# A change to a kernel

A Trainium2 kernel in raw Bass. Each change is traced through the code before it is run; then its result is given, and at the end why.

## The inputs

From the reference program:

~~~python
D_MODEL = 1024
BATCH = 1
SEQ = 2048
DEPTH = 1
HEAD_DIM = 64
MIX_WIDTH = D_MODEL
RWKV_WIDTH = MIX_WIDTH // 2
ATTN_WIDTH = MIX_WIDTH - RWKV_WIDTH
RWKV_HEADS = RWKV_WIDTH // HEAD_DIM
ATTN_Q_HEADS = ATTN_WIDTH // HEAD_DIM
ATTN_KV_HEADS = 2
ATTN_GROUP = ATTN_Q_HEADS // ATTN_KV_HEADS
DECAY_LORA = 64
ICLR_LORA = 64
GATE_LORA = 128
N_DIRS = 2
WINDOW = 128
BLOCK = 128
REL_BUCKETS = 32
REL_MAX_DIST = 128
D_FF = ((8 * D_MODEL // 3 + 127) // 128) * 128
CONV_WIDTH = 3
NORM_EPS = 1e-6
LNX_EPS = 64e-5
RWKV_SPLITS = [RWKV_WIDTH, 2 * RWKV_WIDTH, 3 * RWKV_WIDTH,
               3 * RWKV_WIDTH + DECAY_LORA, 3 * RWKV_WIDTH + DECAY_LORA + ICLR_LORA]
RWKV_COLS = 3 * RWKV_WIDTH + DECAY_LORA + ICLR_LORA + GATE_LORA
KV_COLS = ATTN_KV_HEADS * HEAD_DIM
ATTN_COLS = ATTN_WIDTH + 2 * KV_COLS
N_IN = RWKV_COLS + ATTN_COLS
kernel_name = "hybrid_rwkv7_swa_convglu_encoder"
_drawn_inputs = setup_inputs
def setup_inputs(seed: int = 0) -> dict:
    key = jax.random.key(seed)
    ks = jax.random.split(key, 26)
    L, C = DEPTH, RWKV_WIDTH
    nrm = lambda k, shape, s: jax.random.normal(k, shape, jnp.float32) * s
    return {
        "x": nrm(ks[0], (BATCH, SEQ, D_MODEL), 1.0),
        "g_mix": 1.0 + nrm(ks[1], (L, D_MODEL), 0.02),
        "w_in": nrm(ks[2], (L, D_MODEL, N_IN), D_MODEL ** -0.5),
        "mu_prev": jax.random.uniform(ks[3], (L, RWKV_COLS), jnp.float32, 0.0, 0.5),
        "mu_next": jax.random.uniform(ks[4], (L, RWKV_COLS), jnp.float32, 0.0, 0.5),
        "w0": jax.random.uniform(ks[5], (L, N_DIRS, C), jnp.float32, -6.5, -1.0),
        "w2": nrm(ks[6], (L, N_DIRS, DECAY_LORA, C), 0.1),
        "a0": nrm(ks[7], (L, N_DIRS, C), 0.3),
        "a2": nrm(ks[8], (L, N_DIRS, ICLR_LORA, C), 0.5 * ICLR_LORA ** -0.5),
        "g2": nrm(ks[9], (L, GATE_LORA, C), GATE_LORA ** -0.5),
        "k_k": 0.85 + nrm(ks[10], (L, C), 0.05),
        "k_a": 1.0 + nrm(ks[11], (L, C), 0.05),
        "r_k": nrm(ks[12], (L, RWKV_HEADS, HEAD_DIM), 0.1),
        "lnx_w": 1.0 + nrm(ks[13], (L, C), 0.02),
        "lnx_b": nrm(ks[14], (L, C), 0.01),
        "q_gain": 1.0 + nrm(ks[15], (L, HEAD_DIM), 0.02),
        "k_gain": 1.0 + nrm(ks[16], (L, HEAD_DIM), 0.02),
        "rel_bias": nrm(ks[17], (REL_BUCKETS, ATTN_Q_HEADS), 0.3),
        "sink": nrm(ks[18], (L, ATTN_Q_HEADS), 0.5),
        "w_out": nrm(ks[19], (L, MIX_WIDTH, D_MODEL), MIX_WIDTH ** -0.5),
        "g_ffn": 1.0 + nrm(ks[20], (L, D_MODEL), 0.02),
        "w_up": nrm(ks[21], (L, D_MODEL, 2 * D_FF), D_MODEL ** -0.5),
        "conv_w": nrm(ks[22], (L, CONV_WIDTH, 2 * D_FF), CONV_WIDTH ** -0.5),
        "conv_b": nrm(ks[23], (L, 2 * D_FF), 0.01),
        "w_down": nrm(ks[24], (L, D_FF, D_MODEL), D_FF ** -0.5),
    }
def setup_inputs(seed=0):
    import zlib
    import numpy as np
    out = dict(_drawn_inputs(seed))
    spreads = {}
    factors = {'g_mix': 3.504,
     'w2': 4.276,
     'lnx_w': 28.062,
     'lnx_b': 60.821,
     'q_gain': 8.0,
     'k_gain': 8.0,
     'rel_bias': 7.87,
     'sink': 8.0,
     'g_ffn': 12.647,
     'conv_b': 24.917}
    for name, (base, spread) in spreads.items():
        noise = np.random.default_rng([zlib.crc32(name.encode()), seed]).standard_normal(out[name].shape)
        drawn = base * np.exp(spread * noise) if base else spread * noise
        out[name] = __import__('jax').numpy.asarray(drawn.astype(out[name].dtype))
    for name, factor in factors.items():
        out[name] = (out[name] * factor).astype(out[name].dtype)
    return out
~~~

## The kernel

This version passes the check below. Parts that the changes do not touch are left out, as marked.

~~~python
from contextlib import ExitStack
import numpy as np
import concourse.bass as bass
from concourse import mybir
ALU = mybir.AluOpType
ACT = mybir.ActivationFunctionType
AX_X = mybir.AxisListType.X
F32 = mybir.dt.float32
F32R = mybir.dt.float32r
P = 128
T = 2048
DM = 1024
# ... lines 13 to 15 left out
HD = 64
# ... lines 17 to 20 left out
L = 64
NCH = T // L
# ... lines 23 to 32 left out
def columns_at(widths):
    at, out = 0, {}
    for name, n in widths.items():
        out[name] = (at, at + n)
        at += n
    return out, at
# ... lines 39 to 59 left out
def semaphores(nc, ctx, phase, names):
    return {n: ctx.enter_context(nc.semaphore(f"{phase}_{n}")) for n in names}
# ... lines 62 to 64 left out
def norm_programs(K, S, x, loaded, gain, sq, inv, scaled, p_ss, hi, lo):
    at = lambda t, k, n: t[:, k, n * NT:(n + 1) * NT]
    def act_program(act):
# ... lines 68 to 83 left out
        for n in range(TN):
            for k in range(KD):
# ... lines 86 to 91 left out
                K.nc.scalar.copy(at(hi, k, n), scaled[:, k % 2]).then_inc(S["high"], 1)
# ... lines 93 to 100 left out
    def dve_program(dve):
        def low(g):
            k, n = g % KD, g // KD
            dve.wait_ge(S["high"], g + 1)
            K.nc.vector.tensor_tensor(at(lo, k, n), scaled[:, k % 2], at(hi, k, n).bitcast(F32),
# ... lines 106 to 131 left out
        S = semaphores(nc, ctx, "start", ["const_in", "rb_in", "x_in0", "x_in1", "x_in2", "x_in3", "ones_set",
                                          "bias_row", "bias_copied", "bias_out"] + NORM_SEMAPHORES)
# ... lines 134 to 188 left out
def attn_project_block(nc, K):
    with ExitStack() as ctx:
        sb = lambda n, s, t=F32: ctx.enter_context(nc.sbuf_tensor("attn_project_" + n, s, t))
        ps = lambda n, s: ctx.enter_context(nc.psum_tensor("attn_project_" + n, s, F32))
        S = semaphores(nc, ctx, "attn_project", ["w_in", "w_hi", "w_lo", "projected", "squared", "copied",
                                                 "summed", "rooted", "inverted", "normed", "turned",
                                                 "v_copied"])
# ... lines 196 to 206 left out
        with nc.Block() as block:
# ... lines 208 to 214 left out
            def _(pe):
# ... lines 216 to 221 left out
                def turn_v(n):
# ... lines 223 to 225 left out
                    for t in range(NT // P):
                        mm = pe.transpose(p_v[:, n % 2, t], raw[:, n % 2, t * P:(t + 1) * P], K.const("ident"))
                    mm.then_inc(S["turned"], 1)
                for m in range(QK + 1):
                    for n in range(TN):
# ... lines 231 to 235 left out
                        toks = slice(n * NT, (n + 1) * NT)
                        for k in range(KD):
                            if n == 0:
                                pe.wait_ge(S["w_lo"], m * KD + k + 1)
                            mm = product(pe, p_proj[:, g % 2], w_hi[:, k], w_lo[:, k], K.h_hi[:, k, toks],
                                         K.h_lo[:, k, toks], k == 0, k == KD - 1)
                            if n == TN - 1 or k == KD - 1:
                                mm.then_inc(S["projected"], 1)
# ... lines 244 to 308 left out
def attention_block(nc, K):
    HH = AH // 2
    with ExitStack() as ctx:
        sb = lambda n, s: ctx.enter_context(nc.sbuf_tensor("attention_" + n, s, F32))
        ps = lambda n, s: ctx.enter_context(nc.psum_tensor("attention_" + n, s, F32))
        S = semaphores(nc, ctx, "attention", [
            "bias_in", "q_zeroed", "sink_neg", "scored", "biased", "max", "neg_max", "exped", "turned",
            "turned_copied", "weighed", "out_turned", "out_copied", "out_saved"]
            + [f"{n}{j}" for j in range(2) for n in ("q_staged", "sink_sub", "sink_exp", "den", "den_inv", "normed")])
# ... lines 318 to 345 left out
        with nc.Block() as block:
            @block.sync
            def _(sp):
                rows = K.bias_rows
                for h in range(AH):
                    src = bass.AP(rows.tensor, h * P * 512 + 127, [[511, P], [1, 3 * P]])
# ... lines 352 to 360 left out
            def _(pe):
# ... lines 362 to 369 left out
                def turn(b, h):
# ... lines 371 to 373 left out
                    for c in range(lo // P, hi // P):
                        mm = pe.transpose(p_t[:, h % 2, c * P:(c + 1) * P],
                                          s_sb[:, h % 4, c * P:(c + 1) * P], ident)
                    mm.then_inc(S["turned"], 1)
                def weigh(b, h):
# ... lines 379 to 383 left out
                    for c in range(lo // P, hi // P):
                        v = K.v_tok[:, bass.ds(b - 1 + c, 1), :].rearrange("p a d -> p (a d)")
                        mm = pe.matmul(p_o[:, j, h % HH, :], prob_t[:, h % 2, c, :], v,
                                       start=(c == lo // P), stop=(c == hi // P - 1))
                    mm.then_inc(S["weighed"], 1)
                def turn_out(b):
# ... lines 390 to 392 left out
                    for u in range(RU):
                        mm = pe.transpose(p_ot[:, u, :],
                                          o_sb[:, 2 * u:2 * u + 2, :].rearrange("p a d -> p (a d)"), ident)
                    mm.then_inc(S["out_turned"], 1)
# ... lines 397 to 408 left out
            def _(act):
                act.wait_ge(S["q_zeroed"], 1)
                def stage(b, j):
                    rows = slice(HD * j, HD * j + HD)
                    wait(act, "scored", b * AH - AH + HH * j + HH)
                    nc.scalar.activation(q_heads[rows, HH * j:HH * j + HH, :],
                                         K.qk[rows, 0:HH, bass.ds(b * P, P)], ACT.Copy,
# ... lines 416 to 422 left out
                def sink_exp(b, j):
                    half = slice(HH * j, HH * j + HH)
# ... lines 425 to 460 left out
            def _(dve):
# ... lines 462 to 465 left out
                def sink_sub(b, j):
                    half = slice(HH * j, HH * j + HH)
# ... lines 468 to 471 left out
                def norm(b, j):
                    half = slice(HH * j, HH * j + HH)
# ... lines 474 to 512 left out
def rwkv_project_block(nc, K):
    RKV = 3 * RU
    with ExitStack() as ctx:
        sb = lambda n, s, t=F32: ctx.enter_context(nc.sbuf_tensor("rwkv_project_" + n, s, t))
        S = semaphores(nc, ctx, "rwkv_project", ["padded", "keep_a", "keep_set", "w_in", "w_hi", "w_lo"]
                       + [f"{n}{b}" for b in range(2)
                          for n in ("projected", "copied", "mixed0", "mixed1", "mixed2", "stored")]
                       + ["lora_copied"])
# ... lines 521 to 526 left out
        p_proj = ctx.enter_context(nc.psum_tensor("p_rwkv", [P, 2, TN, NT], F32))
# ... lines 528 to 530 left out
        with nc.Block() as block:
# ... lines 532 to 558 left out
            def _(pe):
                def tile(g, b, first, last):
                    pe.wait_ge(S["w_lo"], g * 2 + b + 1)
                    for n in range(TN):
                        if not first:
                            pe.wait_ge(S[f"copied{b}"], (g - 1) * TN + n + 1)
                        toks = slice(n * NT, (n + 1) * NT)
                        for k in range(KD):
                            mm = product(pe, p_proj[:, b, n], w_hi[:, b, k], w_lo[:, b, k],
                                         K.h_hi[:, k, toks], K.h_lo[:, k, toks], k == 0, k == KD - 1)
                        mm.then_inc(S[f"projected{b}"], 1)
# ... lines 570 to 630 left out
def gates_block(nc, K):
    CN = NT // L
    with ExitStack() as ctx:
# ... lines 634 to 637 left out
        S = semaphores(nc, ctx, "gates", by_pe + by_act
                       + ["kk", "kn", "w_in", "k_in0", "k_in1", "saved0", "saved1"])
# ... lines 640 to 654 left out
        with nc.Block() as block:
# ... lines 656 to 678 left out
            def _(pe):
                prime(pe, [S["lora"], S["ss"]])
                pe.wait_ge(S["w_in"], 16)
                def body(n, b, i):
                    for u in range(RU):
# ... lines 684 to 688 left out
                        if u == 0:
                            done(pe, "sq", n)
                            free(pe, "log", n)
                            for v in range(RU):
                                mm = pe.matmul(p_ss[:, v], K.const("heads_ones"), sq[:, v], start=True,
                                               stop=True)
                            mm.then_inc(S["ss"], 1)
                over(pe, body)
            @block.scalar
            def _(act):
                act.dma_start(lora[:, :, :], K.d["lora"]).then_inc(S["w_in"], 16)
                act.sem_inc(S["sig"], 4)
                prime(act, [S[n] for n in by_act if n != "sig"])
                def body(n, b, i):
                    done(act, "kk", n)
                    free(act, "ss", n)
                    nc.scalar.activation(sq[:, :, :], kk[:, b], ACT.Square).then_inc(S["sq"], 1)
                    act.wait_ge(S[f"saved{b}"], i * 48 + 16)
                    for u in range(RU):
                        for j in range(4):
                            act.wait_ge(S["lora"], n * 4 * RU + u * 4 + j + 2)
                            to = out[:, b, :, RU * (j + j // 2) + u, :]
                            nc.scalar.activation(to, by_chunk(p_lora[:, j]), ACT.Sigmoid,
                                                 bias=K.vec("a0" if j % 2 else "w0",
                                                            (j // 2) * RU + u)).then_inc(S["sig"], 1)
                    act.preload_act_table_set("natural_log_exp_and_others")
                    done(act, "ss", n)
                    act.wait_ge(S["kn"], n + 2)
                    nc.scalar.activation(inv[:, :, :], p_ss[:, :, :], ACT.Ln, bias=K.vec("tiny")).then_inc(
                        S["log"], 1)
                    done(act, "log", n)
                    nc.scalar.activation(inv[:, :, :], inv[:, :, :], ACT.Exp, scale=-0.5).then_inc(
                        S["inv"], 1)
                over(act, body)
            @block.gpsimd
            def _(pool):
                prime(pool, [S["kk"]])
                def body(n, b, i):
                    pool.wait_ge(S[f"k_in{b}"], i * 16 + 16)
                    free(pool, "kn", n)
                    free(pool, "sq", n)
                    for u in range(RU):
                        op = nc.gpsimd.tensor_tensor(
                            by_chunk(kk[:, b, u]), keys[:, b, :, u, :],
                            K.vec("k_k", u).unsqueeze(2).to_broadcast([P, CN, L]), ALU.mult)
                    op.then_inc(S["kk"], 1)
                over(pool, body)
            @block.vector
            def _(dve):
                dve.sem_inc(S["kn"], 2)
                def body(n, b, i):
                    dve.wait_ge(S[f"saved{b}"], i * 48 + 16)
                    done(dve, "kk", n)
                    done(dve, "inv", n)
                    for u in range(RU):
                        op = nc.vector.tensor_tensor(out[:, b, :, 2 * RU + u, :], by_chunk(kk[:, b, u]),
                                                     by_chunk(inv[:, u]), ALU.mult)
                    op.then_inc(S["kn"], 1)
                over(dve, body)
        end_phase(nc, S)
def recurrence_block(nc, K):
    NL = len(LEVELS)
    ND = NL - 1
    NDT = NL - 2
    LAST = NCH - 1
    with ExitStack() as ctx:
        def sb(n, *s):
            return [ctx.enter_context(nc.sbuf_tensor(f"rec_{n}{d}", [P, *s], F32)) for d in range(2)]
        def sems(*names):
            return {n: [ctx.enter_context(nc.semaphore(f"rec_{n}{d}")) for d in range(2)] for n in names}
        dma = sems("rkv_in")
        by_pe = sems("ab", "ak", "a", "vbd", "bt", "kt", "p", "dm", "dtm", "x", "z", "u", "h", "y")
        by_dve = sems("scan", "a_t", "r_t", "b_bd", "k_bd", "dec_live", "rb", "d0", "d1", "rk", "akb", "bb",
                      "dt0", "dt1", "dup", "dtup", "uc", "h1", "h2", "y_add")
        by_act = sems("dec", "grow", "v_bd", "a_bd", "r_bd", "asb", "vb", "kb", "pb", "xs", "zs")
        by_pool = sems("b1", "t1", "t2", "kd", "ct")
        S = {**dma, **by_pe, **by_dve, **by_act, **by_pool}
        init = ctx.enter_context(nc.semaphore("rec_init"))
        INIT = 14 + 16
        rkv = sb("rkv", 3 * RU, L)
        gat = sb("gat", 3 * RU, L)
        csum = sb("csum", RU, L)
        dec = sb("dec", RU, L + 1)
        grow = sb("grow", RU, L)
        b1 = sb("b1", RU, L)
        kd = sb("kd", RU, L)
        ar = sb("ar", RU, 2 * L)
        a_bd = sb("a_bd", RU, P)
        b_bd = sb("b_bd", RU, P)
        k_bd = sb("k_bd", RU, P)
        v_bd = sb("v_bd", RU, P)
        r_bd = sb("r_bd", RU, P)
        dec_live = sb("dec_live", RU)
        a_low = sb("a_low", RU, P)
        rb_bd = sb("rb_bd", RU, P)
        rk_bd = sb("rk_bd", RU, P)
        ak_bd = sb("ak_bd", RU, P)
        D = sb("D", RU, P)
        DT = sb("DT", RU, P)
        ct = sb("ct", NL, RU, P)
        vtok_bd = sb("vtok_bd", RU, P)
        btok_bd = sb("btok_bd", RU, P)
        ktok_bd = sb("ktok_bd", RU, P)
        pb = sb("pb", RU, P)
        xs = sb("xs", RU, P)
        us = sb("us", RU, P)
        H = sb("H", RU, P)
        mask_at, mask_cols = columns_at(MASK_COLS)
        masks = ctx.enter_context(nc.sbuf_tensor("rec_masks", [P, mask_cols], F32))
        mask_of = lambda n: masks[:, mask_at[n][0]:mask_at[n][1]]
        one_less_ka = ctx.enter_context(nc.sbuf_tensor("rec_oka", [P, RU], F32))
        bank = [[ctx.enter_context(nc.psum_tensor(f"rec_bank{j}{d}", [P, RU, P], F32)) for j in range(4)]
                for d in range(2)]
        turn = lambda ap, d: ap[:, :, ::-1] if d else ap
        over_units = lambda m: m.unsqueeze(1).to_broadcast([P, RU, m.shape[-1]])
        over_time = lambda v: v.unsqueeze(2).to_broadcast([P, RU, L])
        twice = lambda x: x.unsqueeze(2).to_broadcast([P, RU, 2, L])
        blocks2 = lambda m: m.rearrange("p (a t) -> p a t", a=2).unsqueeze(1).to_broadcast([P, RU, 2, L])
        halves2 = lambda x: x.rearrange("p u (a t) -> p u a t", a=2)
        R_, K_, V_ = (slice(RU * j, RU * j + RU) for j in range(3))
        group = lambda d, name: slice(RU * (GATES.index(name) - 2 * d), RU * (GATES.index(name) - 2 * d) + RU)
        decay_of = lambda d: gat[d][:, group(d, f"decay{d}")]
        iclr_of = lambda d: gat[d][:, group(d, f"iclr{d}")]
        kk_of = lambda d: gat[d][:, group(d, "kk")]
        HALVES = [(slice(64 * h, 64 * h + 64), slice(64 * h, 64 * h + 64)) for h in range(2)]
        def tokens(c, d):
            if d == 0:
                return bass.ds(c * L, L)
            return bass.ds((NCH - 1 - c) * L if isinstance(c, int) else c * -L + (NCH - 1) * L, L)
        def done(eng, name, d, c, j=0, per=1):
            eng.wait_ge(S[name][d], c * per + j + 2)
        def free(eng, name, d, c, j=0, per=1):
            eng.wait_ge(S[name][d], c * per + j + 1)
        def start_transpose(eng, tt, d, c):
            done(eng, "asb", d, c)
            eng.wait_ge(S["dm"][d], c * ND + 1)
            tt(DT[d][:, :, :], a_low[d][:, :, :], over_units(mask_of("pair_low2")), ALU.mult).then_inc(
                S["dt0"][d], 1)
            done(eng, "dt0", d, c)
            tt(DT[d][:, :, :], DT[d][:, :, :], over_units(K.const("ident")), ALU.add).then_inc(
                S["dt1"][d], 1)
        def chunks(eng, prep0, main):
            prep0(0)
            with eng.Fori(0, LAST) as c:
                main(c, True)
            main(LAST, False)
        with nc.Block() as block:
            @block.sync
            def _(sp):
                rkv_dram = K.rkv.rearrange("c p m t -> p c (m t)")
                gat_dram = K.gates.rearrange("c p m t -> p c (m t)")
                def load(c):
                    for d in range(2):
                        for n in ("v_bd", "scan", "kd", "b1", "r_t", "a_t"):
                            free(sp, n, d, c)
                        at = c if d == 0 else (NCH - 1 - c if isinstance(c, int) else c * -1 + (NCH - 1))
                        sp.dma_start(rkv[d][:, :, :].rearrange("p m t -> p (m t)"),
                                     rkv_dram[:, bass.ds(at, 1), :]).then_inc(S["rkv_in"][d], 16)
                        sp.dma_start(gat[d][:, :, :].rearrange("p m t -> p (m t)"),
                                     gat_dram[:, bass.ds(at, 1), 2 * d * RU * L:(2 * d + 3) * RU * L]).then_inc(
                            S["rkv_in"][d], 16)
                sp.dma_start(masks[:, :], K.d["masks"]).then_inc(init, 16)
                load(0)
                with sp.Fori(0, LAST) as c:
                    load(c + 1)
            @block.tensor
            def _(pe):
                for n in by_pe:
# ... lines 857 to 865 stand in the diff
                        mm = pe.transpose(to[:, u], x[:, u], ident)
                    return mm
                def main(c, nxt):
                    for d in range(2):
                        B = bank[d]
                        done(pe, "a_bd", d, c)
                        done(pe, "b_bd", d, c)
                        free(pe, "xs", d, c)
                        each(B[3], a_bd[d], b_bd[d]).then_inc(S["a"][d], 1)
# ... lines 875 to 884 stand in the diff
                    for d in range(2):
                        done(pe, "rb", d, c)
                        done(pe, "d0", d, c)
                        turned(bank[d][1], b_bd[d]).then_inc(S["bt"][d], 1)
                        done(pe, "rk", d, c)
                        done(pe, "akb", d, c)
                        turned(bank[d][2], k_bd[d]).then_inc(S["kt"][d], 1)
                        done(pe, "ct", d, c, 0, NL)
                        done(pe, "d1", d, c)
                        done(pe, "vb", d, c)
                        each(bank[d][0], ct[d][:, 0], D[d]).then_inc(S["p"][d], 1)
                    for l in range(NL):
                        if l > 0:
                            for d in range(2):
                                done(pe, "ct", d, c, l, NL)
                                done(pe, "dup", d, c, l - 1, ND)
                                each(bank[d][0], ct[d][:, l], D[d]).then_inc(S["p"][d], 1)
                        if l == 1:
                            for d in range(2):
# ... lines 904 to 912 stand in the diff
                                done(pe, "xs", d, c)
                                done(pe, "dtup", d, c, NDT - 1, NDT)
                                each(bank[d][2], D[d], xs[d]).then_inc(S["z"][d], 1)
                            for d in range(2):
                                done(pe, "pb", d, c, l, NL)
                                done(pe, "zs", d, c)
                                each(bank[d][0], pb[d], xs[d]).then_inc(S["u"][d], 1)
                            break
                        for d in range(2):
                            done(pe, "pb", d, c, l, NL)
                            if l == 0:
                                done(pe, "dt1", d, c)
                                done(pe, "bb", d, c)
                            else:
                                done(pe, "dtup", d, c, l - 1, NDT)
                            each(bank[d][1], DT[d], pb[d]).then_inc(S["dm"][d], 1)
                        if l < NDT:
                            for d in range(2):
                                if l == 0:
                                    done(pe, "kb", d, c)
                                each(bank[d][2], pb[d], DT[d]).then_inc(S["dtm"][d], 1)
# ... lines 934 to 949 stand in the diff
            def _(act):
                for n in by_act:
                    prime(act, S[n])
                act.wait_ge(init, INIT)
                def spread(dst, src):
                    for rows, cols in HALVES:
                        op = nc.scalar.copy(dst[rows, :, cols], src[rows])
                    return op
                def prep_decays(c, d):
                    done(act, "scan", d, c)
                    for n in ("a_t", "r_t", "dec_live"):
                        free(act, n, d, c)
                    nc.scalar.activation(dec[d][:, :, 1:L + 1], csum[d][:, :, :], ACT.Exp,
                                         scale=-KAPPA).then_inc(S["dec"][d], 1)
                    for n in ("b_bd", "k_bd"):
                        free(act, n, d, c)
                    nc.scalar.activation(grow[d][:, :, :], csum[d][:, :, :], ACT.Exp,
                                         scale=KAPPA).then_inc(S["grow"][d], 1)
                def prep_values(c, d):
                    act.wait_ge(S["rkv_in"][d], c * 32 + 32)
                    free(act, "vbd", d, c)
                    spread(v_bd[d], turn(rkv[d][:, V_], d)).then_inc(S["v_bd"][d], 1)
                def prep_spread(c, d):
                    done(act, "a_t", d, c)
                    free(act, "x", d, c)
                    spread(a_bd[d], ar[d][:, :, 0:L]).then_inc(S["a_bd"][d], 1)
                    done(act, "r_t", d, c)
                    free(act, "y", d, c)
                    spread(r_bd[d], ar[d][:, :, L:2 * L]).then_inc(S["r_bd"][d], 1)
                def main(c, nxt):
                    for d in range(2):
                        done(act, "a", d, c)
                        free(act, "ct", d, c, 0, NL)
                        free(act, "dt0", d, c)
                        nc.scalar.copy(a_low[d][:, :, :], bank[d][3][:, :, :]).then_inc(S["asb"][d], 1)
                        done(act, "vbd", d, c)
                        free(act, "y", d, c)
                        nc.scalar.copy(vtok_bd[d][:, :, :], bank[d][0][:, :, :]).then_inc(S["vb"][d], 1)
                    for d in range(2):
                        done(act, "kt", d, c)
                        free(act, "h", d, c)
                        nc.scalar.copy(ktok_bd[d][:, :, :], bank[d][2][:, :, :]).then_inc(S["kb"][d], 1)
                    for l in range(NL):
                        for d in range(2):
                            done(act, "p", d, c, l, NL)
                            if l == 0:
                                free(act, "u", d, c)
                            else:
                                done(act, "dm", d, c, l - 1, ND)
                            if 1 <= l <= NDT:
                                done(act, "dtm", d, c, l - 1, NDT)
                            nc.scalar.copy(pb[d][:, :, :], bank[d][0][:, :, :]).then_inc(S["pb"][d], 1)
                        if l == 1:
                            for d in range(2):
                                done(act, "x", d, c)
                                free(act, "u", d, c)
                                free(act, "uc", d, c)
                                nc.scalar.copy(xs[d][:, :, :], bank[d][3][:, :, :]).then_inc(S["xs"][d], 1)
                        if nxt:
                            for d in range(2):
                                if l == 1:
                                    prep_decays(c + 1, d)
                                if l == 2:
                                    prep_values(c + 1, d)
                    for d in range(2):
                        done(act, "z", d, c)
                        nc.scalar.copy(xs[d][:, :, :], bank[d][2][:, :, :]).then_inc(S["zs"][d], 1)
                    for d in range(2):
                        if nxt:
                            prep_spread(c + 1, d)
                def prep0(c):
                    for f in (prep_decays, prep_values, prep_spread):
                        for d in range(2):
                            f(c, d)
                chunks(act, prep0, main)
            @block.gpsimd
            def _(pool):
                for n in by_pool:
                    prime(pool, S[n])
                nc.gpsimd.memset(K.y[:, :, :], 0.0).then_inc(init, 1)
                pool.wait_ge(init, INIT)
                tt = nc.gpsimd.tensor_tensor
                def prep_iclr(c, d):
                    pool.wait_ge(S["rkv_in"][d], c * 32 + 32)
                    free(pool, "b_bd", d, c)
                    icl = turn(iclr_of(d), d)
                    tt(b1[d][:, :, :], icl, turn(kk_of(d), d), ALU.mult).then_inc(S["b1"][d], 1)
                    free(pool, "k_bd", d, c)
                    tt(kd[d][:, :, :], icl, over_time(K.vec("k_a")), ALU.mult).then_inc(S["t1"][d], 1)
                    done(pool, "t1", d, c)
                    tt(kd[d][:, :, :], kd[d][:, :, :], over_time(one_less_ka[:, :]), ALU.add).then_inc(
                        S["t2"][d], 1)
                    done(pool, "t2", d, c)
                    tt(kd[d][:, :, :], kd[d][:, :, :], turn(rkv[d][:, K_], d), ALU.mult).then_inc(
                        S["kd"][d], 1)
                def main(c, nxt):
                    for l in range(NL):
                        mask = mask_of("level_masks")[:, l * P:(l + 1) * P]
                        for d in range(2):
                            if l == 0:
                                done(pool, "asb", d, c)
                                pool.wait_ge(S["p"][d], c * NL + 1)
                            tt(ct[d][:, l], a_low[d][:, :, :], over_units(mask), ALU.mult).then_inc(
                                S["ct"][d], 1)
                            if l == 0 and d == 0:
                                start_transpose(pool, tt, d, c)
                        if nxt and l == 2:
                            for d in range(2):
                                prep_iclr(c + 1, d)
                def prep0(c):
                    for d in range(2):
                        prep_iclr(c, d)
                chunks(pool, prep0, main)
            @block.vector
            def _(dve):
                for n in by_dve:
                    prime(dve, S[n])
                for d in range(2):
                    for t in (a_bd, b_bd, k_bd, v_bd, r_bd, H):
                        nc.vector.memset(t[d][:, :, :], 0.0).then_inc(init, 1)
                    nc.vector.memset(dec[d][:, :, 0:1], 1.0)
                nc.vector.tensor_scalar(one_less_ka[:, :], K.vec("k_a"), -1.0, 1.0, ALU.mult,
                                        ALU.add).then_inc(init, 1)
                dve.wait_ge(init, INIT)
                tt = nc.vector.tensor_tensor
                def prep_scan(c, d):
                    dve.wait_ge(S["rkv_in"][d], c * 32 + 32)
                    free(dve, "grow", d, c)
                    for u in range(RU):
                        x = decay_of(d)[:, u]
                        op = nc.vector.tensor_tensor_scan(csum[d][:, u], mask_of("ones_row"),
                                                          x[:, ::-1] if d else x, 0.0, ALU.mult, ALU.add)
                    op.then_inc(S["scan"][d], 1)
                def prep_scaled(c, d):
                    done(dve, "dec", d, c)
                    for n in ("ak", "a_bd", "r_bd"):
                        free(dve, n, d, c)
                    nc.vector.scalar_tensor_tensor(out=ar[d][:, :, 0:L], in0=turn(kk_of(d), d), scalar=-1.0,
                                                   in1=dec[d][:, :, 0:L], op0=ALU.mult,
                                                   op1=ALU.mult).then_inc(S["a_t"][d], 1)
                    tt(ar[d][:, :, L:2 * L], turn(rkv[d][:, R_], d), dec[d][:, :, 1:L + 1],
                       ALU.mult).then_inc(S["r_t"][d], 1)
                    for n in ("grow", "b1", "kd"):
                        done(dve, n, d, c)
                    free(dve, "bt", d, c)
                    for rows, cols in HALVES:
                        op = tt(b_bd[d][rows, :, cols], b1[d][rows], grow[d][rows], ALU.mult)
                    op.then_inc(S["b_bd"][d], 1)
                    free(dve, "kt", d, c)
                    for rows, cols in HALVES:
                        op = tt(k_bd[d][rows, :, cols], kd[d][rows], grow[d][rows], ALU.mult)
                    op.then_inc(S["k_bd"][d], 1)
                def main(c, nxt):
                    ident = over_units(K.const("ident"))
                    for d in range(2):
                        free(dve, "h2", d, c)
                        nc.vector.tensor_copy(dec_live[d][:, :], dec[d][:, :, L]).then_inc(
                            S["dec_live"][d], 1)
                    for d in range(2):
                        B1, B2 = bank[d][1], bank[d][2]
                        done(dve, "ab", d, c)
                        free(dve, "u", d, c)
                        tt(halves2(D[d]), twice(B1[:, :, 0:L]), blocks2(mask_of("pair_up2")),
                           ALU.mult).then_inc(S["d0"][d], 1)
                        done(dve, "d0", d, c)
                        tt(D[d][:, :, :], D[d][:, :, :], ident, ALU.add).then_inc(S["d1"][d], 1)
                        free(dve, "y", d, c)
                        tt(halves2(rb_bd[d]), twice(B1[:, :, L:]), blocks2(mask_of("incl2")),
                           ALU.mult).then_inc(S["rb"][d], 1)
                        done(dve, "ak", d, c)
                        tt(halves2(rk_bd[d]), twice(B2[:, :, L:]), blocks2(mask_of("incl2")),
                           ALU.mult).then_inc(S["rk"][d], 1)
                        free(dve, "x", d, c)
                        tt(halves2(ak_bd[d]), twice(B2[:, :, 0:L]), blocks2(mask_of("strict2")),
                           ALU.mult).then_inc(S["akb"][d], 1)
                        if d == 1:
                            start_transpose(dve, tt, d, c)
                    for d in range(2):
                        done(dve, "bt", d, c)
                        free(dve, "h", d, c)
                        nc.vector.tensor_copy(btok_bd[d][:, :, :], bank[d][1][:, :, :]).then_inc(
                            S["bb"][d], 1)
                    for l in range(ND):
                        for d in range(2):
                            done(dve, "dm", d, c, l, ND)
                            tt(D[d][:, :, :], bank[d][1][:, :, :], D[d][:, :, :], ALU.add).then_inc(
                                S["dup"][d], 1)
                        if l < NDT:
                            for d in range(2):
                                done(dve, "dtm", d, c, l, NDT)
                                tt(DT[d][:, :, :], bank[d][2][:, :, :], DT[d][:, :, :], ALU.add).then_inc(
                                    S["dtup"][d], 1)
# ... lines 1142 to 1147 left out
                    for d in range(2):
                        done(dve, "u", d, c)
                        free(dve, "y", d, c)
                        tt(us[d][:, :, :], bank[d][0][:, :, :], xs[d][:, :, :], ALU.add).then_inc(S["uc"][d], 1)
                    for d in range(2):
                        done(dve, "y", d, c)
                        to = K.y[:, :, tokens(c, d)]
                        done(dve, "h", d, c)
                        tt(H[d][:, :, :], bank[d][1][:, :, :], H[d][:, :, :], ALU.add).then_inc(
                            S["h1"][d], 1)
                        for rows, cols in HALVES:
                            op = tt(to[rows], turn(bank[d][2][rows, :, cols], d), to[rows], ALU.add)
# ... lines 1160 to 1162 left out
                        tt(H[d][:, :, :], H[d][:, :, :],
# ... lines 1164 to 1169 left out
                chunks(dve, prep0, main)
        end_phase(nc, {(n, d): s[d] for n, s in S.items() for d in range(2)} | {"i": init})
def finish_rwkv_block(nc, K):
    STEPS = TN * RU
    with ExitStack() as ctx:
        sb = lambda n, s: ctx.enter_context(nc.sbuf_tensor("finish_" + n, s, F32))
        ps = lambda n, s: ctx.enter_context(nc.psum_tensor("finish_" + n, s, F32))
        S = semaphores(nc, ctx, "finish", [
            "mean", "square_mean", "dot", "gate", "centred", "norm0", "key3", "bonus", "with_bonus", "done",
            "squared", "log", "inv", "norm1", "key1", "key0", "key2", "attn_in", "w_in", "rkv_in0",
            "rkv_in1", "rest"])
# ... lines 1181 to 1197 left out
        toks = lambda n: slice(n * NT, (n + 1) * NT)
        loaded = lambda eng, n: eng.wait_ge(S[f"rkv_in{n % 2}"], 48 * (n // 2 + 1))
        with nc.Block() as block:
            @block.sync
            def _(sp):
                for n in range(TN):
                    at = slice(n * (NT // L), (n + 1) * (NT // L))
                    for name in ("bonus", "key3", "key2", "key0"):
                        done(sp, name, (n - 1) * RU - 1)
                    sp.dma_start(rkv[:, n % 2].rearrange("p c m t -> p c (m t)"),
                                 K.rkv.rearrange("c p m t -> p c (m t)")[:, at, :]).then_inc(
                        S[f"rkv_in{n % 2}"], 16)
                    for d in range(2):
                        g = GATES.index(f"iclr{d}") * RU * L
                        sp.dma_start(icl[:, n % 2, d].rearrange("p c m t -> p c (m t)"),
                                     K.gates.rearrange("c p m t -> p c (m t)")[:, at, g:g + RU * L]).then_inc(
# ... lines 1214 to 1307 left out
def out_project_block(nc, K):
    MP = KD // 2
    with ExitStack() as ctx:
        sb = lambda n, s, t=F32: ctx.enter_context(nc.sbuf_tensor("out_" + n, s, t))
        S = semaphores(nc, ctx, "out", ["w_in0", "w_in1", "x_in", "w_hi", "w_lo", "mix_hi", "mix_lo",
                                        "summed", "added", "saved"])
# ... lines 1314 to 1319 left out
        p_o = ctx.enter_context(nc.psum_tensor("out_p", [P, 2, TN, NT], F32))
        mix = lambda k: K.y[:, k] if k < RU else K.attn[:, k - RU]
        steps = [(mp, k) for mp in range(MP) for k in range(KD)]
        with nc.Block() as block:
# ... lines 1324 to 1341 left out
            def _(pe):
                for g, (mp, k) in enumerate(steps):
# ... lines 1344 to 1346 left out
                    for i in range(2):
                        for n in range(TN):
                            if k == 0 and mp >= 1:
                                pe.wait_ge(S["added"], ((mp - 1) * 2 + i) * TN + n + 1)
                            toks = slice(n * NT, (n + 1) * NT)
# ... lines 1352 to 1364 left out
            def _(dve):
# ... lines 1366 to 1375 left out
                for g, (mp, k) in enumerate(steps):
                    if g + 1 < len(steps):
                        split(g + 1)
                    if k == KD - 1:
                        dve.wait_ge(S["x_in"], 16 * (mp + 1))
                        for i in range(2):
                            for n in range(TN):
                                dve.wait_ge(S["summed"], g * SUMS + i * TN + n + 1)
                                toks = slice(n * NT, (n + 1) * NT)
# ... lines 1385 to 1387 left out
def second_norm_block(nc, K):
    with ExitStack() as ctx:
        sb = lambda n, s: ctx.enter_context(nc.sbuf_tensor("norm2_" + n, s, F32))
        S = semaphores(nc, ctx, "norm2", NORM_SEMAPHORES)
        sq = sb("sq", [P, 2, NT])
        inv = sb("inv", [P, 2, NT])
        p_ss = ctx.enter_context(nc.psum_tensor("norm2_p", [P, 2, NT], F32))
# ... lines 1395 to 1407 left out
def up_block(nc, K):
    with ExitStack() as ctx:
# ... lines 1410 to 1413 left out
        S = semaphores(nc, ctx, "up", by_dve + by_act + by_pe + ["w_in", "w_hi", "w_lo", "padded", "saved"])
# ... lines 1415 to 1420 left out
        p_u = ctx.enter_context(nc.psum_tensor("up_p", [P, 2, TN, NT], F32))
# ... lines 1422 to 1428 left out
        with nc.Block() as block:
# ... lines 1430 to 1449 left out
            def _(pe):
                prime(pe, [S[n] for n in by_pe])
                def body(j, last):
                    for half, c in enumerate("gv"):
                        pe.wait_ge(S["w_lo"], j * 2 + half + 1)
                        for n in range(TN):
                            toks = slice(n * NT, (n + 1) * NT)
                            pe.wait_ge(S["copied_" + c], j * TN + n + 1)
                            for k in range(KD):
                                mm = product(pe, p_u[:, half, n], w_hi[:, half, k], w_lo[:, half, k],
                                             K.h_hi[:, k, toks], K.h_lo[:, k, toks], k == 0, k == KD - 1)
                            mm.then_inc(S["proj_" + c], 1)
# ... lines 1462 to 1523 left out
def down_block(nc, K):
    SLOTS = FT // 2
    with ExitStack() as ctx:
        sb = lambda n, s, t=F32: ctx.enter_context(nc.sbuf_tensor("down_" + n, s, t))
        S = semaphores(nc, ctx, "down", [f"w_in{k}" for k in range(FT)] + [f"act_in{k}" for k in range(SLOTS)]
                       + ["x_in", "w_hi", "w_lo", "act_hi", "act_lo", "summed", "added", "saved"])
# ... lines 1530 to 1532 left out
        at = sb("act", [P, SLOTS, NT])
# ... lines 1534 to 1545 left out
        with nc.Block() as block:
            @block.sync
            def _(sp):
                sp.sem_inc(S["saved"], 16)
                def load_act(first, k):
                    sp.dma_start(at[:, k % SLOTS], act_dram[:, k, bass.ds(first, NT)]).then_inc(
# ... lines 1552 to 1579 left out
            def _(pe):
                def body(n, last):
                    for k in range(FT):
# ... lines 1583 to 1585 left out
                        for m in range(KD):
                            if k == 0:
                                pe.wait_ge(S["added"], n * KD + m + 1)
                            cols = slice(m * P, (m + 1) * P)
                            product(pe, p_d[:, m], w_hi[:, b, cols], w_lo[:, b, cols], at_hi[:, b],
# ... lines 1591 to 1593 left out
            def _(act):
                act.sem_inc(S["summed"], 2 * KD)
                def split(n, k):
# ... lines 1597 to 1600 left out
                    nc.scalar.copy(at_hi[:, k % 2], at[:, k % SLOTS]).then_inc(S["act_hi"], 1)
# ... lines 1602 to 1609 left out
            def _(dve):
                dve.sem_inc(S["added"], KD)
                def split(n, k):
# ... lines 1613 to 1616 left out
                    nc.vector.tensor_tensor(at_lo[:, k % 2], at[:, k % SLOTS], at_hi[:, k % 2].bitcast(F32),
# ... lines 1618 to 1635 left out
def build(nc, d, out):
# ... lines 1637 to 1643 left out
    K.bias_rows = nc.dram_tensor("bias_rows", [AH, P, 512], F32, kind=d["_scratch"]).ap()
    K.rkv = nc.dram_tensor("rkv_chunks", [NCH, P, 3 * RU, L], F32, kind=d["_scratch"]).ap()
    K.gates = nc.dram_tensor("gate_chunks", [NCH, P, len(GATES) * RU, L], F32, kind=d["_scratch"]).ap()
# ... lines 1647 to 1657 left out
def phases(nc, K):
    hold = lambda n, s, t=F32, side="left": nc.sbuf_tensor(n, s, t, side=side)
    wide = [P, KD, T]
    right = ExitStack()
    with hold("h_hi", wide, F32R) as K.h_hi, hold("h_lo", wide, F32R) as K.h_lo:
# ... lines 1663 to 1670 left out
    with hold("y", [P, RU, T]) as K.y:
        recurrence_block(nc, K)
        with hold("attn", [P, RU, T]) as K.attn:
            finish_rwkv_block(nc, K)
            right.close()
            K.x2 = right.enter_context(hold("x2", wide, F32, "right"))
            out_project_block(nc, K)
    with hold("h2_hi", wide, F32R) as K.h_hi, hold("h2_lo", wide, F32R) as K.h_lo:
# ... lines 1679 to 1682 left out
def kernel(**inputs):
# ... lines 1684 to 1691 left out
    def tiles(w, cols):
        w = w[:, cols]
# ... lines 1694 to 1716 left out
    laid = dict(
# ... lines 1718 to 1720 left out
        w_attn=tiles(w_in, _np.concatenate([qk_cols, rcols + 640 + _np.arange(128)])), w_rwkv=tiles(w_in, slice(0, rcols)),
        rel_bias=g["rel_bias"], lora=lora, g2=g["g2"][0],
        w_out=tiles(g["w_out"][0], slice(None)),
        w_up=_np.stack([tiles(w_up[:, :FT * 128], slice(None)), tiles(w_up[:, FT * 128:], slice(None))],
# ... lines 1725 to 1736 left out
~~~

## The check

Each version is built for the chip and then run in the instruction-level simulator with its race detector on. The run must end, and the outputs must be finite and agree with the reference within bounds. A version can fail by a data race, a semaphore race, a deadlock, NaN or inf, wrong values, a read of memory that it has not written, or a refusal by the build. The simulator fills memory that was never written with NaN and refuses most reads of bytes that still belong to an earlier tile.

## Change 1, to the kernel above

~~~diff
--- before.py
+++ after.py
@@ -857,9 +857,14 @@
                     prime(pe, S[n])
                 pe.wait_ge(init, INIT)
                 ident = K.const("ident")
-                def each(to, lhs, rhs):
+                def head_pair(to, lhs, rhs, start, stop, wide=False):
+                    for rows, cols in HALVES:
+                        at = slice(0, P) if wide else cols
+                        mm = pe.matmul(to[rows, at], lhs[rows, cols], rhs[rows, at], start=start, stop=stop)
+                    return mm
+                def each(to, lhs, rhs, wide=False):
                     for u in range(RU):
-                        mm = pe.matmul(to[:, u], lhs[:, u], rhs[:, u], start=True, stop=True)
+                        mm = head_pair(to[:, u], lhs[:, u], rhs[:, u], True, True, wide)
                     return mm
                 def turned(to, x):
                     for u in range(RU):
@@ -875,10 +880,10 @@
                         for n in ("a_t", "r_t"):
                             done(pe, n, d, c)
                         free(pe, "h1", d, c)
-                        each(B[1], b_bd[d], ar[d]).then_inc(S["ab"][d], 1)
+                        each(B[1], b_bd[d], ar[d], wide=True).then_inc(S["ab"][d], 1)
                         done(pe, "k_bd", d, c)
                         free(pe, "y_add", d, c)
-                        each(B[2], k_bd[d], ar[d]).then_inc(S["ak"][d], 1)
+                        each(B[2], k_bd[d], ar[d], wide=True).then_inc(S["ak"][d], 1)
                         done(pe, "v_bd", d, c)
                         free(pe, "uc", d, c)
                         turned(B[0], v_bd[d]).then_inc(S["vbd"][d], 1)
@@ -904,9 +909,8 @@
                                 free(pe, "h2", d, c)
                                 done(pe, "asb", d, c)
                                 for u in range(RU):
-                                    pe.matmul(bank[d][3][:, u], a_bd[d][:, u], H[d][:, u], start=True, stop=False)
-                                    mm = pe.matmul(bank[d][3][:, u], ak_bd[d][:, u], vtok_bd[d][:, u],
-                                                   start=False, stop=True)
+                                    head_pair(bank[d][3][:, u], a_bd[d][:, u], H[d][:, u], True, False)
+                                    mm = head_pair(bank[d][3][:, u], ak_bd[d][:, u], vtok_bd[d][:, u], False, True)
                                 mm.then_inc(S["x"][d], 1)
                         if l == NL - 1:
                             for d in range(2):
@@ -934,16 +938,15 @@
                     for d in range(2):
                         done(pe, "uc", d, c)
                         for u in range(RU):
-                            pe.matmul(bank[d][1][:, u], btok_bd[d][:, u], us[d][:, u], start=True, stop=False)
-                            mm = pe.matmul(bank[d][1][:, u], ktok_bd[d][:, u], vtok_bd[d][:, u], start=False,
-                                           stop=True)
+                            head_pair(bank[d][1][:, u], btok_bd[d][:, u], us[d][:, u], True, False)
+                            mm = head_pair(bank[d][1][:, u], ktok_bd[d][:, u], vtok_bd[d][:, u], False, True)
                         mm.then_inc(S["h"][d], 1)
                         done(pe, "r_bd", d, c)
                         for u in range(RU):
                             to = bank[d][2][:, u]
-                            pe.matmul(to, H[d][:, u], r_bd[d][:, u], start=True, stop=False)
-                            pe.matmul(to, vtok_bd[d][:, u], rk_bd[d][:, u], start=False, stop=False)
-                            mm = pe.matmul(to, us[d][:, u], rb_bd[d][:, u], start=False, stop=True)
+                            head_pair(to, H[d][:, u], r_bd[d][:, u], True, False)
+                            head_pair(to, vtok_bd[d][:, u], rk_bd[d][:, u], False, False)
+                            mm = head_pair(to, us[d][:, u], rb_bd[d][:, u], False, True)
                         mm.then_inc(S["y"][d], 1)
                 chunks(pe, lambda c: None, main)
             @block.scalar
~~~

### Trace

1. The diff, hunk by hunk.
- Hunk 1 adds `head_pair`: one 128×128 matmul becomes two, one per entry of `HALVES`, with `lhs[rows, cols]`, `rhs[rows, at]` and `to[rows, at]`. `each` gains `wide`. This touches every `each` call on `bank[d][0..3]`.
- Hunk 2 sets `wide=True` for `B[1]` ("ab") and `B[2]` ("ak"), rhs `ar[d]`.
- Hunk 3 moves the "x" group in `bank[d][3]` to `head_pair`.
- Hunk 4 moves the "h" group (`bank[d][1]`) and the "y" group (`bank[d][2]`) to `head_pair`.
- No semaphore, wait or tensor is added or removed.

2. Shapes and legality. `RU` is defined in lines left out. `to[:, u]` is [128,128], `ar` is `RU, 2 * L` and 512 RWKV channels make 4 units of 128, so RU = 4. One `bank` tensor is then 4×128×4 B = 2 KiB, one PSUM bank, and eight tensors fill PSUM.
- Half 0: lhs [0:64, 0:64], rhs [0:64, 0:64], out [0:64, 0:64]; K = M = N = 64.
- Half 1: all three at [64:128, 64:128].
- Wide: rhs and out are [64, 128].
Are the tile positions legal? The Trainium skill, "TensorE: Matmul & The Clock Gate", takes the row position from the operands' start partition and the column position from the output's start partition, at 0/32/64/96. The positions here are (0,0) and (64,64), and both match.

3. Semaphore counts. `head_pair` and `each` return the last matmul, and `.then_inc` is attached once per group as before. Counts for c = 0, 15 and 31 are unchanged. The same page states that matmuls start and end in program order, so the last half's increment covers the earlier halves.

4. Do two row tiles collide in one bank? Half 0 writes partitions 0–63 (quadrants 0, 1), and half 1 writes 64–127 (quadrants 2, 3) of the same bank, from different row tiles with no wait between them. The Trainium skill, "PSUM — Partial Sum Buffer", quotes the vendor warning that different row tiles cannot access one bank at the same time. Its measured collision is for one bank × quadrant, and these quadrants are disjoint. A detector working by whole bank could flag the pair, so this stays a possible fault from the first "a" matmul on.

5. Accumulation flags. For the "x" group with u = 0, the order is half 0 start, half 1 start, half 0 accumulate, half 1 accumulate. A start clears bits over the bank × the quadrants it writes. Half 1's start therefore leaves half 0's bits in quadrants 0–1 alone. At u = 1 the start clears u = 0's bits only after u = 0's group has ended. The three-term "y" group follows the same pattern. The diagonal sums are right.

6. Is the diagonal arithmetic equal? With a block-diagonal lhs, out[0:64, :] = lhs[0:64, 0:64]ᵀ · rhs[0:64, :]. The wide form writes all 128 columns on both halves, so `B1[:, :, 0:L]` and `B1[:, :, L:]` are fully written, and "ab" and "ak" close. The narrow form never writes `to[0:64, 64:128]` or `to[64:128, 0:64]`. The old matmul wrote the product zeros there. The readers of those bytes decide the rest.

7. Bank 3, chunk 0. The first PE work is `each(B[3], a_bd[d], b_bd[d]).then_inc(S["a"][d], 1)`, narrow. The reader is `nc.scalar.copy(a_low[d][:, :, :], bank[d][3][:, :, :])` after `done(act, "a", d, c)`, and it covers the whole bank. Who writes the off-diagonal blocks of `rec_bank3d` before that?
- The printed writers of `bank[d][3]` are "a" and "x", both narrow now.
- `turned` targets banks 0, 1 and 2 only.
- The DVE memsets cover `a_bd, b_bd, k_bd, v_bd, r_bd, H` and `dec`, all SBUF.
Nothing writes those blocks under this name. The physical bank does have earlier owners: `p_rwkv` is [P, 2, TN, NT], which is 2 × 2048 fp32 = 16 KiB per partition, all of PSUM, written on all 128 partitions by `product`. The `gates` tensors `p_ss` and `p_lora` follow it. At c = 0, d = 0 the copy therefore reads 64 columns × 4 units per partition that hold an earlier tensor's data. This happens on every schedule.

8. What would follow if that read were let through? `a_low` is used only through masks: `ct = a_low * level_masks` and `DT = a_low * pair_low2`. The mask contents are left out. Finite stale values could be zeroed there, and NaN would survive the multiply. `xs` takes `bank[d][3]` whole at l == 1, unmasked, with the same stale blocks.

9. Banks 0, 1 and 2. At c = 0 these are first written whole: bank 0 by `turned(B[0], v_bd[d])`, banks 1 and 2 by the wide matmuls and then by the transposes of `b_bd` and `k_bd`. Those SBUF tensors have zero off-diagonals from the memsets, so the banks hold zeros off the diagonal.
- The narrow "p", "dm", "dtm", "z", "u", "h" and "y" writes leave those zeros in place.
- `pb`, `D`, `DT`, `us` and `H` read whole banks of written bytes.
- At c = 1 and c = 31 the wide write dirties banks 1 and 2, and the "bt" and "kt" transposes restore zeros before "dm" and "dtm".
These banks close.

10. Stale data in `xs`. The PE now reads only `rhs[rows, cols]`, so "z" ignores the off-diagonal of `xs`. `nc.scalar.copy(xs[d], bank[d][2])` then overwrites it with bank 2's zeros before `us` adds it. The y read uses `bank[d][2][rows, :, cols]`, diagonal only. The values could thus come out right, which leaves the read in step 7 as the fault in its own right.

11. Weighing. The read of the off-diagonal blocks of `bank[d][3]` is certain and comes at the first ScalarE copy of chunk 0. Those bytes were never written by this tensor and were written by earlier PSUM tensors, which is the case the simulator refuses. The row-tile collision of step 4 would come slightly earlier but is only possible, since the quadrants are disjoint. The forecast is a refused read of memory that still holds another tile's data.

Verdict before the run: it reads memory that it has not written, or goes out of bounds (chance of passing: 8 in 100).

### Result

The version read memory that it had not written, or went out of bounds.

~~~text
RuntimeError: Attempt to read data for psum tensor rec_bank30 (id: 16) accessed memory that's potentially conflicting with
  - gates_p_lora (line 635, 
~~~

## Trying a fix

Step 7 found it. The message's `rec_bank30`, id 16, is `bank[0][3]`; `gates_p_lora` and line 635 belong to the earlier tensor still owning the off-diagonal bytes. The message is cut there. A wide "a" product supplies zeros for both readers, `a_low` and `xs`.

~~~diff
--- before.py
+++ after.py
@@ -877,5 +877,5 @@
                         done(pe, "b_bd", d, c)
                         free(pe, "xs", d, c)
-                        each(B[3], a_bd[d], b_bd[d]).then_inc(S["a"][d], 1)
+                        each(B[3], a_bd[d], b_bd[d], wide=True).then_inc(S["a"][d], 1)
                         for n in ("a_t", "r_t"):
                             done(pe, n, d, c)
~~~

The two wide halves write all 128 columns on all 128 partitions, and the off-diagonal blocks of `b_bd` are memset zeros. The later narrow "x" groups leave those zeros, so `xs` reads written bytes. Banks 0 to 2 are already written whole first. Counts and space stay unchanged. The remaining risk is a complaint about two row tiles in one bank, though their quadrants are disjoint. Chance of passing: 88 in 100.

The patched version passed the check.

The run confirms that zeros written by the wide "a" product satisfy the readers of bank 3; the patched version was not run on a chip. The patch cures the fault and adds no wait. It gives up the narrow output for "a", which again covers 128 columns, while the split of its contraction rows stays. Every other narrow group keeps its form.

## Why change 1 failed

The rule comes from the message: a read such as this ScalarE copy is refused where its bytes still belong to an earlier tensor, even if later masks or diagonal reads would drop them. Before the change the full `pe.matmul(to[:, u], lhs[:, u], rhs[:, u], start=True, stop=True)` wrote all 128 columns of each unit ahead of the same copy.

On a chip the stale data would enter `a_low` and `xs`, since the Trainium skill, "PSUM — Partial Sum Buffer", says a start matmul clears bits and leaves unwritten bytes as they were; but of `xs` and of what is made from `a_low` TensorE now reads only diagonal blocks, so harm to outputs is not settled (not run).

The trace in hindsight. Step 7 decided it. One detail of step 11 is false: the copy into `a_low` is the first ScalarE copy in `main`, not of chunk 0, since `prep0` has already run the copies of `spread`. RU = 4 in step 2 and the size of `p_rwkv` in step 7 were inferred from left-out lines. Step 7 listed the `gates` tensors as later owners, and one of them is the owner reported. Step 8 left the masks open. The result settles that the bytes counted as an earlier tile's. Step 4's possible fault, two row tiles writing one bank in disjoint quadrants, stands in the patched version, which passes, so the detector does not flag it; the vendor warning it cited stays open for the chip (not run).

To carry over. When a full-tile matmul is split into sub-tile matmuls that write only part of a PSUM tensor, list every reader of that tensor and check who writes the skipped bytes, under that tensor's name, before the first read that covers them.
